# A change to a kernel

A Trainium2 kernel in Tile. Each change is traced through the code before it is run; then its result is given, and at the end why.

## The reference

~~~python
import math
import jax, jax.numpy as jnp
from jax import lax
import numpy as np
D_MODEL = 1024
BATCH = 1
SEQ = 1024
DEPTH = 2
N_MIXERS = 2
N_META = 16
POOL_WINDOWS = (2, 4, 8, 16)
N_POOL_GROUPS = len(POOL_WINDOWS)
POOL_GC = D_MODEL // N_POOL_GROUPS
HEAD_DIM = 64
N_HEADS = D_MODEL // (2 * HEAD_DIM)
V_DIM = 2 * HEAD_DIM
Q_BLOCK = 128
N_BUCKETS = 32
MAX_DISTANCE = 128
D_FF = ((8 * D_MODEL + 3 * 256 - 1) // (3 * 256)) * 256
N_POOL_LAYERS = (DEPTH + 1) // 2
N_ATTN_LAYERS = DEPTH // 2
RMS_EPS = 1e-6
NEG_INF = -1e30
kernel_name = "hybrid_pool_diffattn_swiglu"
def rms_norm(x, g):
    xf = x.astype(jnp.float32)
    y = xf * lax.rsqrt(jnp.mean(xf * xf, axis=-1, keepdims=True) + RMS_EPS)
    return (y * g.astype(jnp.float32)).astype(x.dtype)
def pool_mixer(h, w_groups, scale):
    B, L, D = h.shape
    hf = h.astype(jnp.float32)
    c0 = jnp.concatenate([jnp.zeros((B, 1, D), jnp.float32), jnp.cumsum(hf, axis=1)], axis=1)
    t = jnp.arange(L)
    outs = []
    for g, w in enumerate(POOL_WINDOWS):
        sl = slice(g * POOL_GC, (g + 1) * POOL_GC)
        cg = c0[:, :, sl]
        lead = jnp.concatenate([jnp.zeros((B, w - 1, POOL_GC), jnp.float32), cg[:, : L + 1 - w]], axis=1)
        cnt = jnp.minimum(t + 1, w).astype(jnp.float32)[None, :, None]
        pooled = (cg[:, 1:] - lead) / cnt - hf[:, :, sl]
        outs.append(pooled.astype(h.dtype) @ w_groups[g])
    return jnp.concatenate(outs, axis=-1) * scale
def t5_causal_bucket(rel):
    n = jnp.maximum(rel, 0)
    max_exact = N_BUCKETS // 2
    nf = jnp.maximum(n, max_exact).astype(jnp.float32)
    large = max_exact + (jnp.log(nf / max_exact) / math.log(MAX_DISTANCE / max_exact)
                         * (N_BUCKETS - max_exact)).astype(jnp.int32)
    large = jnp.minimum(large, N_BUCKETS - 1)
    return jnp.where(n < max_exact, n, large)
def diff_attention(h, w_qkv, w_o, lq1, lk1, lq2, lk2, subln_g, rel_bias, lambda_init):
    B, L, D = h.shape
    Lp = ((L + Q_BLOCK - 1) // Q_BLOCK) * Q_BLOCK
    pad = ((0, 0), (0, Lp - L), (0, 0))
    qkv = h @ w_qkv
    q, k, v = jnp.split(qkv, 3, axis=-1)
    q = jnp.pad(q, pad).reshape(B, Lp, N_HEADS, 2, HEAD_DIM).transpose(0, 2, 3, 1, 4)
    k = jnp.pad(k, pad).reshape(B, Lp, N_HEADS, 2, HEAD_DIM).transpose(0, 2, 3, 1, 4)
    v = jnp.pad(v, pad).reshape(B, Lp, N_HEADS, V_DIM).transpose(0, 2, 1, 3).astype(jnp.float32)
    lam = (jnp.exp(jnp.sum(lq1.astype(jnp.float32) * lk1.astype(jnp.float32)))
           - jnp.exp(jnp.sum(lq2.astype(jnp.float32) * lk2.astype(jnp.float32))) + lambda_init)
    scale = 1.0 / math.sqrt(HEAD_DIM)
    kpos = jnp.arange(Lp)
    def block(i):
        q0 = i * Q_BLOCK
        qb = lax.dynamic_slice_in_dim(q, q0, Q_BLOCK, axis=3)
        rel = (q0 + jnp.arange(Q_BLOCK))[:, None] - kpos[None, :]
        bias = rel_bias[t5_causal_bucket(rel)].astype(jnp.float32).transpose(2, 0, 1)
        s = jnp.einsum('bhmqd,bhmkd->bhmqk', qb, k).astype(jnp.float32) * scale + bias[None, :, None]
        s = jnp.where(rel >= 0, s, NEG_INF)
        p = jax.nn.softmax(s, axis=-1)
        a = p[:, :, 0] - lam * p[:, :, 1]
        return jnp.einsum('bhqk,bhkv->bhqv', a, v)
    o = lax.map(block, jnp.arange(Lp // Q_BLOCK))
    o = o.transpose(1, 0, 3, 2, 4).reshape(B, Lp, N_HEADS, V_DIM)[:, :L]
    o = rms_norm(o, subln_g) * (1.0 - lambda_init)
    return o.reshape(B, L, D).astype(h.dtype) @ w_o
def swiglu(h, w_gate, w_up, w_down):
    return (jax.nn.silu(h @ w_gate) * (h @ w_up)) @ w_down
def setup_inputs(seed: int = 0) -> dict:
    key = jax.random.key(seed)
    ks = jax.random.split(key, 20)
    f32 = jnp.float32
    nrm = lambda k, s, sc: jax.random.normal(k, s, f32) * sc
    D, F = D_MODEL, D_FF
    return {
        "x": nrm(ks[0], (BATCH, SEQ, D), 1.0),
        "meta_tokens": nrm(ks[1], (N_META, D), 1.0),
        "rel_bias": nrm(ks[2], (N_BUCKETS, N_HEADS), 0.5),
        "mix_norm_g": 1.0 + nrm(ks[3], (DEPTH, D), 0.05),
        "ffn_norm_g": 1.0 + nrm(ks[4], (DEPTH, D), 0.05),
        "pool_w": nrm(ks[5], (N_POOL_LAYERS, N_POOL_GROUPS, POOL_GC, POOL_GC), POOL_GC ** -0.5),
        "pool_scale": 1.0 + nrm(ks[6], (N_POOL_LAYERS, D), 0.1),
        "attn_w_qkv": nrm(ks[7], (N_ATTN_LAYERS, D, 3 * D), D ** -0.5),
        "attn_w_o": nrm(ks[8], (N_ATTN_LAYERS, D, D), D ** -0.5),
        "lambda_q1": nrm(ks[9], (N_ATTN_LAYERS, HEAD_DIM), 0.1),
        "lambda_k1": nrm(ks[10], (N_ATTN_LAYERS, HEAD_DIM), 0.1),
        "lambda_q2": nrm(ks[11], (N_ATTN_LAYERS, HEAD_DIM), 0.1),
        "lambda_k2": nrm(ks[12], (N_ATTN_LAYERS, HEAD_DIM), 0.1),
        "subln_g": 1.0 + nrm(ks[13], (N_ATTN_LAYERS, V_DIM), 0.05),
        "ffn_w_gate": nrm(ks[14], (DEPTH, D, F), D ** -0.5),
        "ffn_w_up": nrm(ks[15], (DEPTH, D, F), D ** -0.5),
        "ffn_w_down": nrm(ks[16], (DEPTH, F, D), F ** -0.5),
        "final_norm_g": 1.0 + nrm(ks[17], (D,), 0.05),
    }
def reference(x, meta_tokens, rel_bias, mix_norm_g, ffn_norm_g, pool_w, pool_scale,
              attn_w_qkv, attn_w_o, lambda_q1, lambda_k1, lambda_q2, lambda_k2, subln_g,
              ffn_w_gate, ffn_w_up, ffn_w_down, final_norm_g):
    B = x.shape[0]
    meta = jnp.broadcast_to(meta_tokens.astype(x.dtype)[None], (B, N_META, D_MODEL))
    h = jnp.concatenate([meta, x], axis=1)
    for i in range(DEPTH):
        hn = rms_norm(h, mix_norm_g[i])
        j = i // N_MIXERS
        if i % N_MIXERS == 0:
            h = h + pool_mixer(hn, pool_w[j], pool_scale[j])
        else:
            lambda_init = 0.8 - 0.6 * math.exp(-0.3 * i)
            h = h + diff_attention(hn, attn_w_qkv[j], attn_w_o[j], lambda_q1[j], lambda_k1[j],
                                   lambda_q2[j], lambda_k2[j], subln_g[j], rel_bias, lambda_init)
        h = h + swiglu(rms_norm(h, ffn_norm_g[i]), ffn_w_gate[i], ffn_w_up[i], ffn_w_down[i])
    h = rms_norm(h, final_norm_g)
    return h[:, N_META:]
_drawn_inputs = setup_inputs
def setup_inputs(seed=0):
    import zlib
    import numpy as np
    out = dict(_drawn_inputs(seed))
    spreads = {}
    factors = {}
    for name, (base, spread) in spreads.items():
        noise = np.random.default_rng([zlib.crc32(name.encode()), seed]).standard_normal(out[name].shape)
        drawn = base * np.exp(spread * noise) if base else spread * noise
        out[name] = __import__('jax').numpy.asarray(drawn.astype(out[name].dtype))
    for name, factor in factors.items():
        out[name] = (out[name] * factor).astype(out[name].dtype)
    return out
~~~

## The kernel

This version passes the check below. Parts that the changes do not touch are left out, as marked.

~~~python
import math
from contextlib import ExitStack
import numpy as np
import concourse.bass as bass
import concourse.tile as tile
from concourse import mybir
F32 = mybir.dt.float32
F32R = mybir.dt.float32r
AF = mybir.ActivationFunctionType
ALU = mybir.AluOpType
AX = mybir.AxisListType
P = 128
D = 1024
KT = D // P
N_META = 16
SEQ = 1024
L = SEQ + N_META
F = 2816
FT = F // P
NH = 8
HD = 64
WC = (348, 348, 344)
C0 = (0, 348, 696)
NCH = 3
WMAX = 348
HALO = 16
KB = 116
NKB = 9
NBUCK = 32
# ... lines 30 to 33 left out
BW = 240
NU = BW + P - 1
VCOLS = {"mix0": 0, "ffn0": 8, "mix1": 16, "ffn1": 24, "fin": 32, "pscale": 40, "subg": 48}
def kblocks(n):
    return [(b, min(KB, L - b * KB)) for b in range(-(-n // KB))]
class Trunk:
    def __init__(self, ctx, tc, ap):
        self.ctx, self.tc, self.nc, self.ap = ctx, tc, tc.nc, ap
        nc = self.nc
        self.const = ctx.enter_context(tc.tile_pool(name="const", bufs=1))
        self.xnp = ctx.enter_context(tc.tile_pool(name="xnp", bufs=6))
        self.wp = ctx.enter_context(tc.tile_pool(name="wp", bufs=4))
        self.psA = ctx.enter_context(tc.tile_pool(name="psA", bufs=2, space=bass.MemoryType.PSUM))
        self.psB = ctx.enter_context(tc.tile_pool(name="psB", bufs=4, space=bass.MemoryType.PSUM))
        c = self.const
        self.ident = c.tile([P, P], F32, name="ident")
        self.ones = c.tile([P, P], F32, name="ones")
        self.vec = c.tile([P, 49], F32, name="vec")
        self.eps = c.tile([P, 1], F32, name="eps")
# ... lines 53 to 59 stand in the diff
        return self.vec[:, o : o + 1]
    def psb(self, nm):
# ... lines 62 to 75 stand in the diff
        wh, wl = w
        xh, xl = x
# ... lines 78 to 233 stand in the diff
        self.vdram = tc.dram_tile((NH, NU + 1), F32, name="vdram")
        self.lam = c.tile([P, 1], F32, name="lam")
        self.subg = c.tile([P, 1], F32, name="subg")
        with tc.tile_pool(name="su", bufs=1) as su:
            rb = su.tile([NBUCK + 1, NH], F32, name="rb")
            oh = su.tile([NBUCK + 1, NU + 1], F32, name="oh")
# ... lines 240 to 242 left out
            ps = self.psb("ps_bias")
# ... lines 244 to 247 left out
            lv = su.tile([P, 4, HD], F32, name="lv")
            for i in range(4):
                nc.sync.dma_start(lv[:, i, :], ap["lam"][i : i + 1, :].to_broadcast([P, HD]))
            pr = su.tile([P, 2, HD], F32, name="pr")
            nc.vector.tensor_tensor(pr[:, 0, :], lv[:, 0, :], lv[:, 1, :], op=ALU.mult)
            nc.vector.tensor_tensor(pr[:, 1, :], lv[:, 2, :], lv[:, 3, :], op=ALU.mult)
            sm = su.tile([P, 2], F32, name="sm")
            nc.vector.tensor_reduce(sm, pr, op=ALU.add, axis=AX.X)
            ex = su.tile([P, 2], F32, name="ex")
            nc.scalar.activation(ex, sm, AF.Exp)
# ... lines 258 to 264 stand in the diff
        ps = self.psb(f"bflip_{h}")
        self.nc.tensor.matmul(ps[:, :BW], self.flip, raw, start=True, stop=True)
        t = self.ap_pool.tile([P, BW], F32, tag="bias", name=f"bias_{h}")
        self.nc.scalar.copy(t, ps[:, :BW])
        return t
    def attn_prep(self, h):
        s = {"w": {}}
        s["bias"] = self.load_bias(h)
        pl = self.ap_pool
        s["qh"] = pl.tile([P, L], F32R, tag="qh", name=f"qh_{h}")
# ... lines 275 to 281 stand in the diff
        nc, ap = self.nc, self.ap
        wi, c = divmod(step, NCH)
        if c == 0:
            s["w"][wi] = self.load_w(ap["wqkv"][wi * NH + h], self.wp, f"w{wi}_{h}", "w")
        wt = s["w"][wi]
        a = N_META if (wi == 0 and c == 0) else 0
        b = WC[c]
        xh, xl = xn[c]
        ps = self.psb(f"pj_{h}_{wi}_{c}")
        for k in range(KT):
            ww = [t[:, k * P : k * P + P] for t in wt]
            self.mm3(ps[:, : b - a], ww, (xh[:, k, a:b], xl[:, k, a:b]), k == 0, k == KT - 1)
        o, w = C0[c] + a, b - a
        if wi == 0:
            qh, ql = s["qh"][:, o : o + w], s["ql"][:, o : o + w]
            nc.scalar.activation(qh, ps[:, :w], AF.Copy, scale=HD ** -0.5)
            nc.vector.scalar_tensor_tensor(ql, ps[:, :w], HD ** -0.5, qh.bitcast(F32), op0=ALU.mult, op1=ALU.subtract)
        elif wi == 1:
            kh, kl = s["kh"][:, o : o + w], s["kl"][:, o : o + w]
# ... lines 301 to 311 stand in the diff
                vh = s["vhl"][:rows, 3 * c + i0 : 3 * c + i1, 0:P]
                vl = s["vhl"][:rows, 3 * c + i0 : 3 * c + i1, P : 2 * P]
                nc.scalar.copy(vh, pt[:rows, i0:i1, :])
                nc.vector.tensor_tensor(vl, pt[:rows, i0:i1, :], vh.bitcast(F32), op=ALU.subtract)
    def scores(self, h, s, i):
        nc = self.nc
        pl = self.ap_pool
# ... lines 319 to 321 left out
        k0 = n - nk
        nseg = 1 if nk <= 512 else 2
        w = nk // nseg
        if nseg == 1:
            t = self.psa(f"s_{h}_{i}")
            main = [t[:, m : m + 1, :w] for m in range(2)]
        else:
            main = [self.psa(f"s{m}_{h}_{i}")[:, :, :w] for m in range(2)]
        ovf = [self.psb(f"so{m}_{h}")[:, :N_META] for m in range(2)] if k0 else None
        def score(outs, ka, kb):
            for pi, (qq, kk) in enumerate((("qh", "kh"), ("qh", "kl"), ("ql", "kh"))):
                for m in range(2):
                    r = slice(HD * m, HD * m + HD)
                    nc.tensor.matmul(outs[m], s[qq][r, q0 : q0 + P], s[kk][r, ka:kb], start=pi == 0, stop=pi == 2)
        for g in range(nseg):
            score([main[m][:, g, :] for m in range(2)], k0 + g * w, k0 + (g + 1) * w)
        if k0:
            score(ovf, 0, N_META)
        bw = min(BW, n)
        bias = s["bias"][:, BW - bw :]
# ... lines 342 to 352 stand in the diff
                nc.vector.tensor_tensor(nm2[:, 1:2], nm2[:, 0:1], nm, op=ALU.min)
# ... lines 354 to 376 stand in the diff
        ah = self.ap_pool.tile([KB, NKB, P], F32R, tag="ath", name=f"ath_{h}_{i}")
        al = self.ap_pool.tile([KB, NKB, P], F32R, tag="atl", name=f"atl_{h}_{i}")
        for b0 in range(0, len(bl), 4):
            grp = bl[b0 : b0 + 4]
            pt = self.psb(f"at_{h}_{i}_{b0}").rearrange("p (b n) -> p b n", n=P)
            for j, (kb, rows) in enumerate(grp):
                nc.tensor.transpose(pt[:rows, j, :], a[:, kb * KB : kb * KB + rows], self.ident)
            rows = grp[0][1]
            assert all(r == rows for _, r in grp)
# ... lines 386 to 391 stand in the diff
            last = j == len(bl) - 1
            def full(stop):
                nc.tensor.matmul(po[:, : 2 * P], ah[:rows, kb, :], v, start=j == 0, stop=stop)
            def part():
                nc.tensor.matmul(po[:, :P], al[:rows, kb, :], v[:, :P], start=False, stop=False)
            if last:
                part()
                full(True)
            else:
                full(False)
                part()
        nc.scalar.copy(o8[:, i, :], po[:, P : 2 * P])
        nc.vector.tensor_tensor(o8[:, i, :], po[:, :P], o8[:, i, :], op=ALU.add)
        sq = self.sp.tile([P, P], F32, tag="osq", bufs=1, name=f"osq_{h}_{i}")
        nc.scalar.activation(sq, o8[:, i, :], AF.Square, accum_out=ssq[:, i : i + 1])
    def finish_head(self, h, o8, ssq):
        nc = self.nc
        st = self.sp.tile([P, 8], F32, tag="ost", name=f"ost_{h}")
        nc.scalar.activation(st, ssq, AF.Sqrt, bias=self.eps, scale=1.0 / (2 * HD))
# ... lines 411 to 468 stand in the diff
            for m in range(KT):
# ... lines 470 to 476 stand in the diff
    def run(self):
# ... lines 478 to 518 stand in the diff
    large = max_exact + (np.log(nf / np.float32(max_exact)) / np.float32(math.log(MAXDIST / max_exact)) * np.float32(NBUCK - max_exact)).astype(np.int32)
    large = np.minimum(large, NBUCK - 1)
    return np.where(n < max_exact, n, large)
def constants():
    onehot = np.zeros((NBUCK + 1, NU + 1), np.float32)
    delta = (NU - 1 - np.arange(NU)) - (P - 1)
    for x, d in enumerate(delta):
# ... lines 526 to 531 left out
    cnt = np.ones((P, 4, HALO), np.float32)
# ... lines 533 to 543 left out
def kernel(**inputs):
# ... lines 545 to 547 left out
    con = np.ascontiguousarray
# ... lines 549 to 554 left out
    vecs = np.concatenate(
        [gv(v["mix_norm_g"][0]), gv(v["ffn_norm_g"][0]), gv(v["mix_norm_g"][1]), gv(v["ffn_norm_g"][1]),
         gv(v["final_norm_g"]), gv(v["pool_scale"][0]), v["subln_g"][0].reshape(P, 1)], axis=1)
    pw = v["pool_w"][0].reshape(2, 2, 2, P, 2 * P).transpose(0, 3, 1, 2, 4).reshape(2, P, D)
    qkv = v["attn_w_qkv"][0]
    arrs = {
        "x": con(xt),
        "vecs": con(vecs),
        "pw": con(pw),
        "gate": con(np.concatenate([cols(v["ffn_w_gate"][l], FT) for l in range(2)])),
        "up": con(np.concatenate([cols(v["ffn_w_up"][l], FT) for l in range(2)])),
# ... lines 566 to 571 stand in the diff
    arrs.update(constants())
    nc = _bacc.Bacc("TRN2", target_bir_lowering=False, num_devices=1, dynamic_dma_scratch_size=1024)
    arrays, ap = {}, {}
    for name, a in arrs.items():
        arrays[f"in_{name}_dram"] = a
        ap[name] = nc.dram_tensor(f"in_{name}_dram", a.shape, mybir.dt.from_np(a.dtype), kind="ExternalInput").ap()
    ap["out"] = nc.dram_tensor("out_0_dram", (D, SEQ), F32, kind="ExternalOutput").ap()
# ... lines 579 to 582 left out
~~~

## The check

Each version is built for the chip and then run in the instruction-level simulator with its race detector on. The run must end, and the outputs must be finite and agree with the reference within bounds. A version can fail by a data race, a semaphore race, a deadlock, NaN or inf, wrong values, a read of memory that it has not written, or a refusal by the build. The simulator fills memory that was never written with NaN and refuses most reads of bytes that still belong to an earlier tile. Tile gives a tile its slot at its first write; tiles of one tag take their slots in the order in which the code first writes them, while other ready work may be reordered; a deadlock over slots is found when the kernel is built. The race detector takes semaphore waits and drains, with what follows from them, as order. Queue order serves between TensorE's matmuls and transposes, except in the row-tile case below; on another engine it does not order a compute instruction's write after an earlier compute instruction's read, whatever the distance. It also counts as data races, when nothing orders them, two engines on one PSUM bank and 32-partition quadrant, reads included; two matmuls from different row tiles of one tiling mode into one bank and quadrant; and two Pool instructions in which different Q7 cores both read or both write the same 16 partitions, the cores being counted from each operand's start partition. A wait on an engine's compute instruction covers its earlier compute instructions. Most reads of SBUF or PSUM bytes last written under another tensor's name are refused, padding included.

## Change 1, to the kernel above

~~~diff
--- before.py
+++ after.py
@@ -53,7 +53,6 @@
         self.flip = c.tile([P, P], F32, name="flip")
         nc.vector.memset(self.ones, 1.0)
         nc.vector.memset(self.eps, EPS)
-        nc.sync.dma_start(self.vec, ap["vecs"])
         self.hs = None
     def gcol(self, nm, k):
         o = VCOLS[nm] + k
@@ -62,14 +61,15 @@
         return self.psB.tile([P, 512], F32, tag="b", name=nm)
     def psa(self, nm):
         return self.psA.tile([P, 2, 512], F32, tag="a", name=nm)
-    def load_w(self, src, pool, nm, tag):
-        nc = self.nc
-        raw = self.wp.tile([P, D], F32, tag="raw", bufs=3, name=f"raw_{nm}")
+    def load_w(self, src, pool, nm, tag, eng=None):
+        nc = self.nc
+        eng = eng or nc.vector
+        raw = self.wp.tile([P, D], F32, tag="raw", bufs=2, name=f"raw_{nm}")
         nc.sync.dma_start(raw, src)
         wh = pool.tile([P, D], F32R, tag=f"{tag}h", name=f"{nm}_h")
         wl = pool.tile([P, D], F32R, tag=f"{tag}l", name=f"{nm}_l")
         nc.scalar.copy(wh, raw)
-        nc.vector.tensor_tensor(wl, raw, wh.bitcast(F32), op=ALU.subtract)
+        eng.tensor_tensor(wl, raw, wh.bitcast(F32), op=ALU.subtract)
         return wh, wl
     def mm3(self, out, w, x, first, last):
         nc = self.nc
@@ -78,156 +78,173 @@
         nc.tensor.matmul(out, wh, xh, start=first, stop=False)
         nc.tensor.matmul(out, wh, xl, start=False, stop=False)
         nc.tensor.matmul(out, wl, xh, start=False, stop=last)
-    def rstd(self, h, a, b, nm):
+    def rstd(self, h, a, b, nm, how="pool"):
         nc = self.nc
         w = b - a
+        ps = self.psb(f"ms_{nm}")
         acc = self.tp.tile([P, WMAX], F32, tag="acc", name=f"acc_{nm}")
+        eng = nc.vector if how == "dve" else nc.gpsimd
         for k in range(KT):
-            sq = self.tp.tile([P, WMAX], F32, tag="sq", name=f"sq_{nm}_{k}")
+            sq = self.tp.tile([P, WMAX], F32, tag="sq", bufs=3, name=f"sq_{nm}_{k}")
             nc.scalar.activation(sq[:, :w], h[:, k, a:b], AF.Square)
-            if k == 0:
+            if how == "pe":
+                nc.tensor.matmul(ps[:, :w], self.ones, sq[:, :w], start=k == 0, stop=k == KT - 1)
+            elif k == 0:
                 prev = sq
             elif k == 1:
-                nc.vector.tensor_tensor(acc[:, :w], prev[:, :w], sq[:, :w], op=ALU.add)
+                eng.tensor_tensor(acc[:, :w], prev[:, :w], sq[:, :w], op=ALU.add)
             else:
-                nc.vector.tensor_tensor(acc[:, :w], acc[:, :w], sq[:, :w], op=ALU.add)
-        ps = self.psb(f"ms_{nm}")
-        nc.tensor.matmul(ps[:, :w], self.ones, acc[:, :w], start=True, stop=True)
+                eng.tensor_tensor(acc[:, :w], acc[:, :w], sq[:, :w], op=ALU.add)
+        if how != "pe":
+            nc.tensor.matmul(ps[:, :w], self.ones, acc[:, :w], start=True, stop=True)
         nc.scalar.activation(acc[:, :w], ps[:, :w], AF.Sqrt, bias=self.eps, scale=1.0 / D)
         r = self.tp.tile([P, WMAX], F32, tag="rstd", name=f"rstd_{nm}")
         nc.vector.reciprocal(r[:, :w], acc[:, :w])
         return r
-    def norm_split(self, h, c, a, b, g, nm):
+    def norm_split(self, h, c, a, b, g, nm, how="pool", npool=3):
         nc = self.nc
         w = b - a
-        r = self.rstd(h, a, b, nm)
+        r = self.rstd(h, a, b, nm, how)
         xh = self.xnp.tile([P, KT, WMAX + HALO], F32R, tag="xx", name=f"xh_{nm}")
         xl = self.xnp.tile([P, KT, WMAX + HALO], F32R, tag="xx", name=f"xl_{nm}")
         for k in range(KT):
-            t = self.tp.tile([P, WMAX], F32, tag="sq", name=f"xt_{nm}_{k}")
+            t = self.tp.tile([P, WMAX], F32, tag="sq", bufs=3, name=f"xt_{nm}_{k}")
             nc.vector.scalar_tensor_tensor(t[:, :w], h[:, k, a:b], self.gcol(g, k), r[:, :w], op0=ALU.mult, op1=ALU.mult)
             nc.scalar.copy(xh[:, k, a:b], t[:, :w])
-            nc.vector.tensor_tensor(xl[:, k, a:b], t[:, :w], xh[:, k, a:b].bitcast(F32), op=ALU.subtract)
+            eng = nc.gpsimd if (k % 2 == 1 and k // 2 < npool) else nc.vector
+            eng.tensor_tensor(xl[:, k, a:b], t[:, :w], xh[:, k, a:b].bitcast(F32), op=ALU.subtract)
         return xh, xl
     def new_h(self, nm):
         return [self.hp.tile([P, KT, WMAX], F32, tag=f"h{c}", name=f"h{c}_{nm}") for c in range(NCH)]
     def open_ffn_pools(self, ctx):
         tc = self.tc
-        self.hp = ctx.enter_context(tc.tile_pool(name="hp", bufs=1))
-        self.dp = ctx.enter_context(tc.tile_pool(name="dp", bufs=4))
-        self.fp = ctx.enter_context(tc.tile_pool(name="fp", bufs=8))
-        self.tp = ctx.enter_context(tc.tile_pool(name="tp", bufs=2))
-    def pool_mixer(self):
-        nc, ap = self.nc, self.ap
-        pw = []
-        for j in range(2):
-            pw.append(self.load_w(ap["pw"][j], self.wp, f"pw{j}", "w"))
-        prev = None
-        xn = []
-        with self.tc.tile_pool(name="mx", bufs=2) as mx:
-            for c in range(NCH):
-                w = WC[c]
-                h = self.hs[c]
-                r = self.rstd(h, 0, w, f"m0{c}")
-                hr = self.xnp.tile([P, KT, WMAX + HALO], F32, tag="xx", name=f"hr_{c}")
-                if c == 0:
-                    nc.gpsimd.memset(hr[:, :, :HALO], 0.0)
-                else:
-                    nc.gpsimd.tensor_copy(hr[:, :, :HALO], prev[:, :, WC[c - 1] : WC[c - 1] + HALO])
-                for k in range(KT):
-                    nc.vector.scalar_tensor_tensor(hr[:, k, HALO : HALO + w], h[:, k, :w], self.gcol("mix0", k), r[:, :w], op0=ALU.mult, op1=ALU.mult)
-                prev = hr
-                for g in range(4):
-                    win = 2 << g
-                    src = hr[:, 2 * g : 2 * g + 2, :]
-                    lo = 0
-                    s = 1
-                    while s < win:
-                        dst = mx.tile([P, 2, WMAX + HALO], F32, tag="ws", name=f"ws_{c}_{g}_{s}")
-                        lo += s
-                        nc.vector.tensor_tensor(dst[:, :, lo : HALO + w], src[:, :, lo : HALO + w], src[:, :, lo - s : HALO + w - s], op=ALU.add)
-                        src = dst
-                        s *= 2
-                    if c == 0:
-                        nc.gpsimd.tensor_tensor(
-                            src[:, :, HALO : HALO + HALO],
-                            src[:, :, HALO : HALO + HALO],
-                            self.cnt[:, g : g + 1, :].to_broadcast([P, 2, HALO]),
-                            op=ALU.mult,
-                        )
-                    ps_ = []
-                    for kk in range(2):
-                        k = 2 * g + kk
-                        t = self.tp.tile([P, WMAX], F32, tag="sq", name=f"pt_{c}_{k}")
-                        nc.vector.scalar_tensor_tensor(t[:, :w], src[:, kk, HALO : HALO + w], 1.0 / win, hr[:, k, HALO : HALO + w], op0=ALU.mult, op1=ALU.subtract)
-                        ph = self.fp.tile([P, WMAX], F32R, tag="ah", name=f"ph_{c}_{k}")
-                        pl = self.fp.tile([P, WMAX], F32R, tag="al", name=f"pl_{c}_{k}")
-                        nc.scalar.copy(ph[:, :w], t[:, :w])
-                        nc.vector.tensor_tensor(pl[:, :w], t[:, :w], ph[:, :w].bitcast(F32), op=ALU.subtract)
-                        ps_.append((ph[:, :w], pl[:, :w]))
-                    wv = [t.rearrange("p (g k n) -> p g k n", g=2, k=2) for t in pw[g // 2]]
-                    for mm in range(2):
-                        m = 2 * g + mm
-                        ps = self.psb(f"pm_{c}_{m}")
-                        for kk in range(2):
-                            ww = [t[:, g % 2, kk, mm * P : mm * P + P] for t in wv]
-                            self.mm3(ps[:, :w], ww, ps_[kk], kk == 0, kk == 1)
-                        nc.vector.scalar_tensor_tensor(h[:, m, :w], ps[:, :w], self.gcol("pscale", m), h[:, m, :w], op0=ALU.mult, op1=ALU.add)
-                xn.append(self.norm_split(h, c, 0, w, "ffn0", f"f0{c}"))
-        return xn
-    def ffn(self, l, xn, rng, nf=2):
+        self.hp = ctx.enter_context(tc.tile_pool(name="hp", bufs=1, reuse_waits="tile"))
+        self.dp = ctx.enter_context(tc.tile_pool(name="dp", bufs=4, reuse_waits="tile"))
+        self.fp = ctx.enter_context(tc.tile_pool(name="fp", bufs=8, reuse_waits="tile"))
+        self.tp = ctx.enter_context(tc.tile_pool(name="tp", bufs=2, reuse_waits="tile"))
+    def mix_chunk(self, c, mx, pw):
+        nc = self.nc
+        w = WC[c]
+        h = self.hs[c]
+        r = self.rstd(h, 0, w, f"m0{c}", "pe" if c == 0 else "pool")
+        hr = self.xnp.tile([P, KT, WMAX + HALO], F32, tag="xx", name=f"hr_{c}")
+        if c == 0:
+            nc.gpsimd.memset(hr[:, :, :HALO], 0.0)
+        else:
+            nc.gpsimd.tensor_copy(hr[:, :, :HALO], self.prev_hr[:, :, WC[c - 1] : WC[c - 1] + HALO])
+        self.prev_hr = hr
+        for g in range(4):
+            win = 2 << g
+            for k in (2 * g, 2 * g + 1):
+                nc.vector.scalar_tensor_tensor(hr[:, k, HALO : HALO + w], h[:, k, :w], self.gcol("mix0", k), r[:, :w], op0=ALU.mult, op1=ALU.mult)
+            hg = hr[:, 2 * g : 2 * g + 2, :]
+            src = hg
+            lo = 0
+            s = 1
+            while s < win:
+                dst = mx.tile([P, 2, WMAX + HALO], F32, tag="ws", name=f"ws_{c}_{g}_{s}")
+                lo += s
+                nc.vector.tensor_tensor(dst[:, :, lo : HALO + w], src[:, :, lo : HALO + w], src[:, :, lo - s : HALO + w - s], op=ALU.add)
+                src = dst
+                s *= 2
+            if c == 0:
+                nc.gpsimd.tensor_tensor(
+                    src[:, :, HALO : HALO + HALO],
+                    src[:, :, HALO : HALO + HALO],
+                    self.cnt[:, g : g + 1, :].to_broadcast([P, 2, HALO]),
+                    op=ALU.mult,
+                )
+            nc.vector.scalar_tensor_tensor(src[:, :, HALO : HALO + w], src[:, :, HALO : HALO + w], 1.0 / win, hg[:, :, HALO : HALO + w], op0=ALU.mult, op1=ALU.subtract)
+            pp = []
+            for kk in range(2):
+                k = 2 * g + kk
+                t = src[:, kk, HALO : HALO + w]
+                ph = self.fp.tile([P, WMAX], F32R, tag="ah", name=f"ph_{c}_{k}")
+                pl = self.fp.tile([P, WMAX], F32R, tag="al", name=f"pl_{c}_{k}")
+                nc.scalar.copy(ph[:, :w], t)
+                eng = nc.gpsimd if kk else nc.vector
+                eng.tensor_tensor(pl[:, :w], t, ph[:, :w].bitcast(F32), op=ALU.subtract)
+                pp.append((ph[:, :w], pl[:, :w]))
+            wv = [t.rearrange("p (g k n) -> p g k n", g=2, k=2) for t in pw[g // 2]]
+            for mm in range(2):
+                m = 2 * g + mm
+                ps = self.psb(f"pm_{c}_{m}")
+                for kk in range(2):
+                    ww = [t[:, g % 2, kk, mm * P : mm * P + P] for t in wv]
+                    self.mm3(ps[:, :w], ww, pp[kk], kk == 0, kk == 1)
+                nc.vector.scalar_tensor_tensor(h[:, m, :w], ps[:, :w], self.gcol("pscale", m), h[:, m, :w], op0=ALU.mult, op1=ALU.add)
+    def ffn(self, l, get_xn, rng, done, nf=2):
         nc, ap = self.nc, self.ap
         chunks = [list(range(i, min(i + nf, FT))) for i in range(0, FT, nf)]
+        xn = [None] * NCH
+        acts, down = {}, {}
+        def phase_a(f, c, g, u):
+            a, b = rng[c]
+            w = b - a
+            xh, xl = xn[c]
+            ps = self.psa(f"gu_{l}_{f}_{c}")
+            for s, wt in ((0, g), (1, u)):
+                for k in range(KT):
+                    ww = [t[:, k * P : k * P + P] for t in wt]
+                    self.mm3(ps[:, s, :w], ww, (xh[:, k, a:b], xl[:, k, a:b]), k == 0, k == KT - 1)
+            st = self.tp.tile([P, WMAX], F32, tag="silu", name=f"s_{l}_{f}_{c}")
+            nc.scalar.activation(st[:, :w], ps[:, 0, :w], AF.Silu)
+            at = self.tp.tile([P, WMAX], F32, tag="act", name=f"a_{l}_{f}_{c}")
+            nc.vector.tensor_tensor(at[:, :w], ps[:, 1, :w], st[:, :w], op=ALU.mult)
+            ah = self.fp.tile([P, WMAX], F32R, tag="ah", name=f"ah_{l}_{f}_{c}")
+            al = self.fp.tile([P, WMAX], F32R, tag="al", name=f"al_{l}_{f}_{c}")
+            nc.scalar.copy(ah[:, :w], at[:, :w])
+            nc.vector.tensor_tensor(al[:, :w], at[:, :w], ah[:, :w].bitcast(F32), op=ALU.subtract)
+            acts[f, c] = (ah[:, :w], al[:, :w])
+        def phase_b(j, fs, c):
+            a, b = rng[c]
+            w = b - a
+            h = self.hs[c]
+            for m in range(KT):
+                ps = self.psb(f"y_{l}_{j}_{c}_{m}")
+                for i, f in enumerate(fs):
+                    ww = [t[:, m * P : m * P + P] for t in down[f]]
+                    self.mm3(ps[:, :w], ww, acts[f, c], i == 0, i == len(fs) - 1)
+                nc.vector.tensor_tensor(h[:, m, a:b], h[:, m, a:b], ps[:, :w], op=ALU.add)
+        def load_gu(f):
+            return (
+                self.load_w(ap["gate"][l * FT + f], self.wp, f"g{l}_{f}", "w"),
+                self.load_w(ap["up"][l * FT + f], self.wp, f"u{l}_{f}", "w"),
+            )
+        def load_d(f):
+            down[f] = self.load_w(ap["down"][l * FT + f], self.dp, f"d{l}_{f}", "d")
         for j, fs in enumerate(chunks):
-            down = {}
-            acts = {}
-            def phase_a(f, c, g, u):
-                a, b = rng[c]
-                w = b - a
-                xh, xl = xn[c]
-                ps = self.psa(f"gu_{l}_{f}_{c}")
-                for s, wt in ((0, g), (1, u)):
-                    for k in range(KT):
-                        ww = [t[:, k * P : k * P + P] for t in wt]
-                        self.mm3(ps[:, s, :w], ww, (xh[:, k, a:b], xl[:, k, a:b]), k == 0, k == KT - 1)
-                st = self.tp.tile([P, WMAX], F32, tag="silu", name=f"s_{l}_{f}_{c}")
-                nc.scalar.activation(st[:, :w], ps[:, 0, :w], AF.Silu)
-                at = self.tp.tile([P, WMAX], F32, tag="act", name=f"a_{l}_{f}_{c}")
-                nc.vector.tensor_tensor(at[:, :w], ps[:, 1, :w], st[:, :w], op=ALU.mult)
-                ah = self.fp.tile([P, WMAX], F32R, tag="ah", name=f"ah_{l}_{f}_{c}")
-                al = self.fp.tile([P, WMAX], F32R, tag="al", name=f"al_{l}_{f}_{c}")
-                nc.scalar.copy(ah[:, :w], at[:, :w])
-                nc.vector.tensor_tensor(al[:, :w], at[:, :w], ah[:, :w].bitcast(F32), op=ALU.subtract)
-                acts[f, c] = (ah[:, :w], al[:, :w])
-            if j == 0:
-                ws = {}
+            first, last = j == 0, j == len(chunks) - 1
+            if first or last:
+                if first:
+                    xn[0] = get_xn(0)
+                ws = {f: load_gu(f) for f in fs}
                 for f in fs:
-                    ws[f] = (
-                        self.load_w(ap["gate"][l * FT + f], self.wp, f"g{l}_{f}", "w"),
-                        self.load_w(ap["up"][l * FT + f], self.wp, f"u{l}_{f}", "w"),
-                    )
-                for f in fs:
-                    down[f] = self.load_w(ap["down"][l * FT + f], self.dp, f"d{l}_{f}", "d")
+                    load_d(f)
+            if first:
+                for c in range(NCH):
+                    if c:
+                        xn[c] = get_xn(c)
+                    for f in fs:
+                        phase_a(f, c, *ws[f])
+                    phase_b(j, fs, c)
+            elif last:
                 for c in range(NCH):
                     for f in fs:
                         phase_a(f, c, *ws[f])
+                    if c:
+                        phase_b(j, fs, c - 1)
+                        done(c - 1)
+                phase_b(j, fs, NCH - 1)
+                done(NCH - 1)
             else:
                 for f in fs:
-                    g = self.load_w(ap["gate"][l * FT + f], self.wp, f"g{l}_{f}", "w")
-                    u = self.load_w(ap["up"][l * FT + f], self.wp, f"u{l}_{f}", "w")
-                    down[f] = self.load_w(ap["down"][l * FT + f], self.dp, f"d{l}_{f}", "d")
+                    ws = load_gu(f)
+                    load_d(f)
                     for c in range(NCH):
-                        phase_a(f, c, g, u)
-            for c in range(NCH):
-                a, b = rng[c]
-                w = b - a
-                for m in range(KT):
-                    ps = self.psb(f"y_{l}_{j}_{c}_{m}")
-                    for i, f in enumerate(fs):
-                        ww = [t[:, m * P : m * P + P] for t in down[f]]
-                        self.mm3(ps[:, :w], ww, acts[f, c], i == 0, i == len(fs) - 1)
-                    h = self.hs[c]
-                    nc.vector.tensor_tensor(h[:, m, a:b], h[:, m, a:b], ps[:, :w], op=ALU.add)
+                        phase_a(f, c, *ws)
+                for c in range(NCH):
+                    phase_b(j, fs, c)
     def setup_bias(self):
         nc, ap, tc = self.nc, self.ap, self.tc
         c = self.const
@@ -258,7 +275,7 @@
             nc.vector.scalar_tensor_tensor(self.lam, ex[:, 0:1], LAMBDA_INIT, ex[:, 1:2], op0=ALU.add, op1=ALU.subtract)
             nc.vector.tensor_scalar(self.subg, self.gcol("subg", 0), 1.0 - LAMBDA_INIT, None, op0=ALU.mult)
     def load_bias(self, h):
-        raw = self.ap_pool.tile([P, BW], F32, tag="vt", bufs=1, name=f"braw_{h}")
+        raw = self.ap_pool.tile([P, BW], F32, tag="vt", bufs=2, name=f"braw_{h}")
         base = self.vdram[h : h + 1, :BW]
         src = bass.AP(tensor=base.tensor, offset=base.offset, ap=[[1, P], [1, BW]])
         self.nc.sync.dma_start(raw, src)
@@ -275,7 +292,6 @@
         s["ql"] = pl.tile([P, L], F32R, tag="ql", name=f"ql_{h}")
         s["kh"] = pl.tile([P, L], F32R, tag="kh", name=f"kh_{h}")
         s["kl"] = pl.tile([P, L], F32R, tag="kl", name=f"kl_{h}")
-        s["vt"] = pl.tile([P, L], F32, tag="vt", bufs=1, name=f"vt_{h}")
         s["vhl"] = pl.tile([KB, NKB, 2 * P], F32R, tag="vhl", name=f"vhl_{h}")
         return s
     def proj_step(self, h, s, xn, step):
@@ -301,11 +317,12 @@
             nc.scalar.copy(kh, ps[:, :w])
             nc.vector.tensor_tensor(kl, ps[:, :w], kh.bitcast(F32), op=ALU.subtract)
         else:
-            nc.scalar.copy(s["vt"][:, o : o + w], ps[:, :w])
+            vt = self.ap_pool.tile([P, WMAX], F32, tag="vt", bufs=2, name=f"vt_{h}_{c}")
+            nc.scalar.copy(vt[:, :w], ps[:, :w])
             pt = self.psb(f"vtr_{h}_{c}").rearrange("p (b n) -> p b n", n=P)
             bl = kblocks(L)[3 * c : 3 * c + 3]
             for i, (kb, rows) in enumerate(bl):
-                nc.tensor.transpose(pt[:rows, i, :], s["vt"][:, kb * KB : kb * KB + rows], self.ident)
+                nc.tensor.transpose(pt[:rows, i, :], vt[:, i * KB : i * KB + rows], self.ident)
             full = 3 if c < 2 else 2
             parts = [(0, full, KB)] + ([(2, 3, L - 8 * KB)] if c == 2 else [])
             for i0, i1, rows in parts:
@@ -342,11 +359,13 @@
         negm = self.sp.tile([P, 2], F32, tag="negm", name=f"negm_{h}_{i}")
         ssum = self.sp.tile([P, 2], F32, tag="ssum", name=f"ssum_{h}_{i}")
         E = []
-        for m in range(2):
+        rs = self.sp.tile([P, 2], F32, tag="rs", name=f"rs_{h}_{i}")
+        E = [None, None]
+        for m in (1, 0):
             tail = main[m][:, nseg - 1, w - bw : w]
             nc.vector.tensor_tensor(tail, tail, bias, op=ALU.add)
-            nc.vector.tensor_reduce(negm[:, m : m + 1], main[m], op=ALU.max, axis=AX.XY, negate=True)
             nm = negm[:, m : m + 1]
+            nc.vector.tensor_reduce(nm, main[m], op=ALU.max, axis=AX.XY, negate=True)
             if k0:
                 nm2 = self.sp.tile([P, 2], F32, tag="nm2", name=f"nm2_{h}_{m}")
                 nc.vector.tensor_reduce(nm2[:, 0:1], ovf[m], op=ALU.max, axis=AX.X, negate=True)
@@ -354,23 +373,24 @@
                 nm = nm2[:, 1:2]
             e = pl.tile([P, NKB * KB], F32, tag=f"e{m}", name=f"e{m}_{h}_{i}")
             ev = e[:, k0:n].rearrange("p (g w) -> p g w", g=nseg)
-            nc.scalar.activation(ev, main[m], AF.Exp, bias=nm, accum_out=ssum[:, m : m + 1])
+            sm = ssum[:, m : m + 1]
+            nc.scalar.activation(ev, main[m], AF.Exp, bias=nm, accum_out=sm)
             if k0:
                 s2 = self.sp.tile([P, 1], F32, tag="s2", name=f"s2_{h}_{m}")
                 nc.scalar.activation(e[:, :k0], ovf[m], AF.Exp, bias=nm, accum_out=s2)
-                nc.vector.tensor_tensor(ssum[:, m : m + 1], ssum[:, m : m + 1], s2, op=ALU.add)
-            E.append(e)
-        rs = self.sp.tile([P, 2], F32, tag="rs", name=f"rs_{h}_{i}")
-        nc.vector.reciprocal(rs, ssum)
-        nc.vector.tensor_tensor(rs[:, 1:2], rs[:, 1:2], self.lam, op=ALU.mult)
-        nc.gpsimd.tensor_scalar(E[1][:, :n], E[1][:, :n], rs[:, 1:2], 1.0, op0=ALU.mult, op1=ALU.mult)
+                nc.vector.tensor_tensor(sm, sm, s2, op=ALU.add)
+            nc.vector.reciprocal(rs[:, m : m + 1], sm)
+            if m:
+                nc.vector.tensor_tensor(rs[:, 1:2], rs[:, 1:2], self.lam, op=ALU.mult)
+                nc.gpsimd.tensor_scalar(e[:, :n], e[:, :n], rs[:, 1:2], 1.0, op0=ALU.mult, op1=ALU.mult)
+            E[m] = e
         nc.vector.scalar_tensor_tensor(E[0][:, :n], E[0][:, :n], rs[:, 0:1], E[1][:, :n], op0=ALU.mult, op1=ALU.subtract)
         nb = -(-n // KB)
         end = min(nb * KB, L)
         if end > n:
             nc.gpsimd.memset(E[0][:, n:end], 0.0)
         return E[0]
-    def attend(self, h, s, i, a, o8, ssq):
+    def flip_a(self, h, i, a):
         nc = self.nc
         n = N_META + P * (i + 1)
         bl = kblocks(n)
@@ -386,6 +406,11 @@
             hv = ah[:rows, b0 : b0 + len(grp), :]
             nc.scalar.copy(hv, pt[:rows, : len(grp), :])
             nc.vector.tensor_tensor(al[:rows, b0 : b0 + len(grp), :], pt[:rows, : len(grp), :], hv.bitcast(F32), op=ALU.subtract)
+        return ah, al
+    def attend(self, h, s, i, aa, o8, ssq):
+        nc = self.nc
+        ah, al = aa
+        bl = kblocks(N_META + P * (i + 1))
         po = self.psb(f"o_{h}_{i}")
         for j, (kb, rows) in enumerate(bl):
             v = s["vhl"][:rows, kb, :]
@@ -411,58 +436,115 @@
         r8 = self.sp.tile([P, 8], F32, tag="r8", name=f"r8_{h}")
         nc.vector.reciprocal(r8, st)
         nc.gpsimd.tensor_tensor(o8, o8, r8.unsqueeze(2).to_broadcast([P, 8, P]), op=ALU.mult)
-        oh = self.ap_pool.tile([P, SEQ], F32R, tag="oh", bufs=1, name=f"oh_{h}")
-        ol = self.ap_pool.tile([P, SEQ], F32R, tag="ol", bufs=1, name=f"ol_{h}")
+        return o8
+    def store_head(self, h, o8, ox, rng):
+        nc = self.nc
+        if ox is None:
+            oh = self.ap_pool.tile([P, SEQ], F32R, tag="oh", bufs=1, name=f"oh_{h}")
+            ol = self.ap_pool.tile([P, SEQ], F32R, tag="ol", bufs=1, name=f"ol_{h}")
         for j in range(2):
             pt = self.psb(f"ot_{h}_{j}")
             for t in range(4):
                 nc.tensor.transpose(pt[:, t * P : t * P + P], o8[:, 4 * j + t, :], self.ident)
-            hv = oh[:, 512 * j : 512 * j + 512]
-            nc.scalar.activation(hv, pt, AF.Copy, scale=self.subg)
-            nc.vector.scalar_tensor_tensor(ol[:, 512 * j : 512 * j + 512], pt, self.subg, hv.bitcast(F32), op0=ALU.mult, op1=ALU.subtract)
-        nc.sync.dma_start(self.odram[h, 0], oh.bitcast(F32))
-        nc.sync.dma_start(self.odram[h, 1], ol.bitcast(F32))
-    def attention(self, xn):
+            lo, hi = 512 * j, 512 * j + 512
+            if ox is None:
+                pieces = [(lo, hi, oh[:, lo:hi], ol[:, lo:hi])]
+            else:
+                pieces = []
+                for c in range(NCH):
+                    a, b = rng[c]
+                    o = C0[c] + a - N_META
+                    p0, p1 = max(lo, o), min(hi, o + b - a)
+                    if p0 < p1:
+                        pieces.append((p0, p1, *[t[:, NH - 1, a + p0 - o : a + p1 - o] for t in ox[c]]))
+            for p0, p1, hv, lv in pieces:
+                src = pt[:, p0 - lo : p1 - lo]
+                nc.scalar.activation(hv, src, AF.Copy, scale=self.subg)
+                nc.vector.scalar_tensor_tensor(lv, src, self.subg, hv.bitcast(F32), op0=ALU.mult, op1=ALU.subtract)
+        if ox is None:
+            nc.sync.dma_start(self.odram[h, 0], oh.bitcast(F32))
+            nc.sync.dma_start(self.odram[h, 1], ol.bitcast(F32))
+    def load_ox(self, c, rng):
+        nc = self.nc
+        a, b = rng[c]
+        o = C0[c] + a - N_META
+        pair = []
+        for hl in range(2):
+            t = self.xnp.tile([P, KT, WMAX + HALO], F32R, tag="xx", name=f"ox_{c}_{hl}")
+            for h0, h1 in ((0, 6), (6, 7)):
+                nc.sync.dma_start(t[:, h0:h1, a:b].bitcast(F32), self.odram[h0:h1, hl, :, o : o + b - a].rearrange("h p n -> p h n"))
+            pair.append(t)
+        return pair
+    def wo_early(self, m, ox, rng):
+        nc = self.nc
+        a, b = rng[0]
+        w = b - a
+        wt = self.load_w(self.ap["wo"][m], self.wp, f"woe_{m}", "w", nc.gpsimd)
+        hx = self.ap_pool.tile([P, WMAX], F32, tag="hx", name=f"hx_{m}")
+        nc.sync.dma_start(hx[:, :w], self.hdram[0, :, m, a:b])
+        ps = self.psb(f"woe_{m}")
+        for k in range(NH - 1):
+            ww = [t[:, k * P : k * P + P] for t in wt]
+            self.mm3(ps[:, :w], ww, [t[:, k, a:b] for t in ox], k == 0, k == NH - 2)
+        nc.vector.tensor_tensor(hx[:, :w], hx[:, :w], ps[:, :w], op=ALU.add)
+        nc.sync.dma_start(self.hdram[0, :, m, a:b], hx[:, :w])
+    def attention(self, xn, rng):
         tc = self.tc
         self.odram = tc.dram_tile((NH, 2, P, SEQ), F32, name="odram")
-        with tc.tile_pool(name="att", bufs=2) as apool, tc.tile_pool(name="att_s", bufs=4) as sp:
+        with tc.tile_pool(name="att", bufs=2, reuse_waits="tile") as apool, tc.tile_pool(name="att_s", bufs=4, reuse_waits="tile") as sp:
             self.ap_pool, self.sp = apool, sp
             cur = self.attn_prep(0)
-            for st in range(9):
-                self.proj_step(0, cur, xn, st)
+            for c in range(NCH):
+                for wi in range(3):
+                    self.proj_step(0, cur, xn, wi * NCH + c)
+            a = self.scores(0, cur, 0)
+            pend = None
+            ox = None
             for h in range(NH):
                 nxt = self.attn_prep(h + 1) if h + 1 < NH else None
                 o8 = apool.tile([P, 8, P], F32, tag="o8", name=f"o8_{h}")
                 ssq = sp.tile([P, 8], F32, tag="ssq", name=f"ssq_{h}")
-                a = self.scores(h, cur, 0)
                 for i in range(8):
+                    if i < 7:
+                        an = self.scores(h, cur, i + 1)
+                    elif nxt is not None:
+                        an = self.scores(h + 1, nxt, 0)
+                    aa = self.flip_a(h, i, a)
                     if nxt is not None:
                         self.proj_step(h + 1, nxt, xn, i)
-                    an = self.scores(h, cur, i + 1) if i < 7 else None
-                    self.attend(h, cur, i, a, o8, ssq)
+                        if i == 7:
+                            self.proj_step(h + 1, nxt, xn, 8)
+                    elif i >= 2:
+                        if i == 2:
+                            ox = [self.load_ox(c, rng) for c in range(NCH)]
+                        self.wo_early(i - 2, ox[0], rng)
+                    self.attend(h, cur, i, aa, o8, ssq)
                     a = an
-                if nxt is not None:
-                    self.proj_step(h + 1, nxt, xn, 8)
+                    if i == 1 and pend is not None:
+                        self.store_head(*pend, None, rng)
                 self.finish_head(h, o8, ssq)
+                pend = (h, o8)
                 cur = nxt
-    def out_proj(self, rng):
+            for m in (6, 7):
+                self.wo_early(m, ox[0], rng)
+            self.store_head(*pend, ox, rng)
+        return ox
+    def wo_tail(self, ox, rng):
         nc, ap = self.nc, self.ap
+        wr = self.load_w(ap["wo7"], self.wp, "wo7", "w")
+        a, b = rng[0]
+        w = b - a
+        for m in range(KT):
+            ps = self.psb(f"wot_{m}")
+            self.mm3(ps[:, :w], [t[:, m * P : m * P + P] for t in wr], [t[:, NH - 1, a:b] for t in ox[0]], True, True)
+            h = self.hs[0]
+            nc.vector.tensor_tensor(h[:, m, a:b], h[:, m, a:b], ps[:, :w], op=ALU.add)
+        xn = [self.norm_split(self.hs[0], 0, a, b, "ffn1", "f10")]
         ws = []
         for m in range(KT):
             pool, tag = (self.wp, "w") if m < 4 else (self.dp, "d")
             ws.append(self.load_w(ap["wo"][m], pool, f"wo_{m}", tag))
-        xs = []
-        for c in range(NCH):
-            a, b = rng[c]
-            o = C0[c] + a - N_META
-            pair = []
-            for hl in range(2):
-                t = self.xnp.tile([P, KT, WMAX + HALO], F32R, tag="xx", name=f"ox_{c}_{hl}")
-                nc.sync.dma_start(t[:, :, a:b].bitcast(F32), self.odram[:, hl, :, o : o + b - a].rearrange("h p n -> p h n"))
-                pair.append(t)
-            xs.append(pair)
-        xn = []
-        for c in range(NCH):
+        for c in range(1, NCH):
             a, b = rng[c]
             w = b - a
             h = self.hs[c]
@@ -470,7 +552,7 @@
                 ps = self.psb(f"wo_{c}_{m}")
                 for k in range(KT):
                     ww = [t[:, k * P : k * P + P] for t in ws[m]]
-                    self.mm3(ps[:, :w], ww, [t[:, k, a:b] for t in xs[c]], k == 0, k == KT - 1)
+                    self.mm3(ps[:, :w], ww, [t[:, k, a:b] for t in ox[c]], k == 0, k == KT - 1)
                 nc.vector.tensor_tensor(h[:, m, a:b], h[:, m, a:b], ps[:, :w], op=ALU.add)
             xn.append(self.norm_split(h, c, a, b, "ffn1", f"f1{c}"))
         return xn
@@ -478,41 +560,51 @@
         nc, tc, ap = self.nc, self.tc, self.ap
         full = [(0, w) for w in WC]
         tail = [(N_META, WC[0]), (0, WC[1]), (0, WC[2])]
-        hdram = tc.dram_tile((NCH, P, KT, WMAX), F32, name="hdram")
+        self.hdram = hdram = tc.dram_tile((NCH, P, KT, WMAX), F32, name="hdram")
         with ExitStack() as fctx:
             self.open_ffn_pools(fctx)
             self.hs = self.new_h("0")
-            for c in range(NCH):
+            def load_x(c):
                 src = ap["x"][:, KT * C0[c] : KT * (C0[c] + WC[c])].rearrange("p (k n) -> p k n", k=KT)
-                nc.sync.dma_start(self.hs[c][:, :, : WC[c]], src)
+                for k0 in (0, 4):
+                    nc.sync.dma_start(self.hs[c][:, k0 : k0 + 4, : WC[c]], src[:, k0 : k0 + 4, :])
             self.cnt = self.const.tile([P, 4, HALO], F32, name="cnt")
+            load_x(0)
+            nc.sync.dma_start(self.vec, ap["vecs"])
             nc.sync.dma_start(self.cnt, ap["cnt"])
+            pw = [self.load_w(ap["pw"][j], self.dp, f"pw{j}", "d") for j in range(2)]
+            load_x(1)
+            load_x(2)
             nc.sync.dma_start(self.ident, ap["ident"])
             nc.sync.dma_start(self.flip, ap["flip"])
-            xn = self.pool_mixer()
-            self.ffn(0, xn, full)
-            xn = []
-            for c in range(NCH):
-                xn.append(self.norm_split(self.hs[c], c, 0, WC[c], "mix1", f"m1{c}"))
-                nc.sync.dma_start(hdram[c, :, :, : WC[c]], self.hs[c][:, :, : WC[c]])
+            with tc.tile_pool(name="mx", bufs=2) as mx:
+                def get_xn(c):
+                    self.mix_chunk(c, mx, pw)
+                    return self.norm_split(self.hs[c], c, 0, WC[c], "ffn0", f"f0{c}", "pe" if c == 0 else "pool")
+                xn = [None] * NCH
+                def done(c):
+                    xn[c] = self.norm_split(self.hs[c], c, 0, WC[c], "mix1", f"m1{c}")
+                    nc.sync.dma_start(hdram[c, :, :, : WC[c]], self.hs[c][:, :, : WC[c]])
+                self.ffn(0, get_xn, full, done)
             self.setup_bias()
-        self.attention(xn)
+        ox = self.attention(xn, tail)
         with ExitStack() as fctx:
             self.open_ffn_pools(fctx)
             self.hs = self.new_h("1")
             for c in range(NCH):
                 nc.sync.dma_start(self.hs[c][:, :, : WC[c]], hdram[c, :, :, : WC[c]])
-            xn = self.out_proj(tail)
-            self.ffn(1, xn, tail)
-            for c in range(NCH):
+            xn1 = self.wo_tail(ox, tail)
+            def final(c):
                 a, b = tail[c]
                 w = b - a
                 h = self.hs[c]
-                r = self.rstd(h, a, b, f"fin{c}")
+                r = self.rstd(h, a, b, f"fin{c}", "dve")
                 o = C0[c] + a - N_META
                 for k in range(KT):
                     nc.vector.scalar_tensor_tensor(h[:, k, a:b], h[:, k, a:b], self.gcol("fin", k), r[:, :w], op0=ALU.mult, op1=ALU.mult)
-                nc.sync.dma_start(ap["out"].rearrange("(k p) n -> p k n", p=P)[:, :, o : o + w], h[:, :, a:b])
+                    if k % 2:
+                        nc.sync.dma_start(ap["out"].rearrange("(k p) n -> p k n", p=P)[:, k - 1 : k + 1, o : o + w], h[:, k - 1 : k + 1, a:b])
+            self.ffn(1, lambda c: xn1[c], tail, final)
 def t5_bucket(n):
     max_exact = NBUCK // 2
     nf = np.maximum(n, max_exact).astype(np.float32)
@@ -566,6 +658,7 @@
         "down": con(v["ffn_w_down"].reshape(2 * FT, P, D)),
         "wqkv": cols(qkv, 3 * NH),
         "wo": cols(v["attn_w_o"][0], KT),
+        "wo7": con(v["attn_w_o"][0][(NH - 1) * P :]),
         "lam": con(np.concatenate([v["lambda_q1"], v["lambda_k1"], v["lambda_q2"], v["lambda_k2"]])),
         "rel_bias": con(v["rel_bias"]),
     }
~~~

### Trace

1. The diff, hunk by hunk.
 - `__init__` drops the `vec` DMA; `run` issues it.
 - `load_w` gains `eng`; tag `raw` goes from 3 slots to 2.
 - `rstd` gains `how` (PE, Pool or DVE sum); tag `sq` gets 3 slots.
 - `norm_split` sends the `xl` subtraction for k = 1, 3, 5 to Pool.
 - The FFN pools get `reuse_waits="tile"`.
 - `pool_mixer` becomes `mix_chunk`, in place in `ws`, with `pw` in tag `d`.
 - `ffn` takes `get_xn` and `done` and reorders its first and last chunks.
 - `vt` shrinks to one chunk, 2 slots.
 - `scores` runs m = 1, then 0; `flip_a` leaves `attend`.
 - `store_head`, `load_ox`, `wo_early`, `wo_tail` and input `wo7` are new; `hdram` is rewritten for chunk 0.
 - `final` stores two k rows at a time.

2. `vec`. Its first reader is `self.gcol("mix0", k)` in `mix_chunk`, called inside `ffn`, after `nc.sync.dma_start(self.vec, ap["vecs"])`. `ident`, `flip` and `cnt` are also loaded before `ffn`. Every reader has its writer first, under the same name.

3. `rstd`. With "pe", k=0 has start and k=7 has stop into one `ms` bank; `acc` is first written by the Sqrt from `ps`. With "pool", k=0 keeps `prev`, k=1 writes `acc`, and k=2..7 accumulate. `prev` and the current `sq` need two of the three slots. Pool touches only SBUF here, and every operand starts at partition 0, so each Q7 core stays on its own 16 partitions. PSUM is read by ScalarE only.

4. `xx`, 6 slots, layer 0. hr_0, xh0, xl0, hr_1, xh1, xl1 fill it. hr_2 needs hr_0, whose last read is the halo copy into hr_1. xh2 needs hr_1, last read by hr_2's halo copy. xl2 needs hr_2, last read inside `mix_chunk(2)`, before `norm_split`. Six live tiles result, and nothing waits on later code.
 In the last chunk, `done(0)` follows `phase_a(f, 1)`; chunk 0's pair was last read in `phase_a(f, 0)`, so two slots come free. `done(1)` and `done(2)` follow the same way. The `xn` filled by `done` is `run`'s list, not `ffn`'s.

5. The weight tags have 4 slots each. Can `d` stick? pw0, pw1, d0, d1 fill it; d2 of chunk j=1 needs pw0, released by `mix_chunk(2)`, earlier in the code. `w`: the four gate/up tiles last through all three c of the first chunk; `mix_chunk` takes none from `w`, and j=1 waits on earlier matmuls. `ah`/`al`: the mixer writes 8 per chunk, consumed at once; the first chunk then holds 2 until `phase_b`. Middle chunks hold 6, and any wait is on an earlier `phase_b` or on the mixer's matmuls. No cycle.

6. The window sums. For g=3: lo = 1, 3, 7, 15, each step reading from `lo - s`, where the source begins. The last step reads from column 7 of the s=4 result. The in-place step overwrites columns 16 onward only, with the same index for read and write. For g=0 `src` is `ws`, never `hg`, so `hr` stays intact. `ws` has 2 slots, and each wait is on the previous group's `ph`/`pl` readers. hr's halo takes `prev_hr` columns w to w+16, the last 16 tokens. Tile orders Pool's `cnt` multiply before the DVE step.

7. `vt`. 3·KB = 348, so block 3c+i begins at C0[c] + 116i, hence `i * KB` locally. For c=2 the last slice is 232 to 344, and 344 columns are written. The index is right, and nothing unwritten is read.

8. Scores one step ahead. At i=7, `scores(h + 1, nxt, 0)` precedes steps 7 and 8. Does it read unwritten q or k? Steps 0–2 are q, 3–5 are k, 6–8 are v; steps 0–6 were issued at i=0..6. Only v is incomplete, and `attend(h+1, 0)` comes after both steps.
 e0 has 2 slots: e0 of i+1 takes the slot of i−1, whose reader `flip_a(i-1)` is earlier. qh of h+1 needs qh of h−1, last used by `scores(h-1, 7)`. vhl of h+1 needs `attend(h-1, 7)`. All earlier. psA (2×2 banks) and psB (4) fill eight banks; each tile's consumers need nothing later.
 In the m loop, `rs[:, 1:2]` is finished and used by Pool while DVE fills `rs[:, 0:1]`; both columns are written before the final read.

9. The delayed store. `o8` of h lives until `store_head` at i=1 of h+1, and only o8 of h+1 is written meanwhile: two slots suffice. Head 6 is stored at h=7, i=1, before `load_ox` at i=2.
 At that load, does `xx` have six free slots? The last reader of mix1's `xn` is `proj_step(7, …, 8)` during h=6. Yes.
 `load_ox` fills rows 0–6; row 7 comes from `store_head(7)`: j=0 gives 0–332 into chunk 0 at 16–348 and 332–512 into chunk 1 at 0–180; j=1 gives 180–348 and chunk 2's 0–344. All 1024 tokens are covered. `wo_early` reads only k=0..6.

10. `wo_early` and `wo_tail`. m=0..5 run at i=2..7, and 6 and 7 after the loop. Each loads `hdram[0,:,m,16:348]`, adds seven heads, and stores it back. hs[0] loads `hdram` later, and Tile follows that DRAM tile; the Trainium skill's DMA page asks for completion waits between dependent DMAs, which Tile emits from that dependency. `wo7` is rows 896–1023, [128, 1024], contraction index on partitions, so `wr[:, m*P:m*P+P]` adds head 7 once. Chunks 1 and 2 use all eight heads.
 ox[0] is last read before norm `f10` takes its slots; ox[1] and ox[2] likewise.

11. Space. FFN phase in bytes: xnp 69,888; wp 40,960; hp 33,408; dp 32,768; fp 22,272; tp 15,312; mx 5,824; constants about 2,200: near 222,632. Attention: xnp 69,888; wp 40,960; att 1,920+33,280+18,432+2,784+16,704+18,432+8,192+8,192+2,784 = 110,720; small tiles about 3,800: near 225,368 of 229,376 less 1,024 of scratch. Against the passing version, raw gives back 4,096 and vt 1,376, while hx adds 2,784: 2,688 less. The FFN phase also falls, by 4,096 − 1,392. Both fit.

12. Operands. Pool now writes F32R tiles from F32 SBUF inputs; the Trainium skill bars Pool from PSUM, and none of these operands is there. `reuse_waits="tile"` is an argument whose builder code is not printed; by name it narrows waits at pool reuse to tiles. The verdict does not rest on guessing at it. `final` stores rows k−1 and k after both are written; its sums run on DVE.

13. Weighing. No step ended in a fault. The riskiest new access is the `hdram` read-modify-write followed by the hs[0] load, closed by Tile's tracking of that DRAM tile; next is `load_ox` taking all six `xx` slots, closed by `proj_step(h + 1, nxt, xn, 8)` at h=6. The remaining doubt is the unseen pool argument. The forecast is a pass.

Verdict before the run: it passes the check (chance of passing: 83 in 100).

### Result

The version passed the check.

## Why change 1 passed

A near version produced NaN or inf:

~~~text
NonfiniteError: odram_7289 has 42496 nan elements, 100%
~~~

From that version to this one:

~~~diff
--- before.py
+++ after.py
@@ -515,7 +515,7 @@
                         if i == 7:
                             self.proj_step(h + 1, nxt, xn, 8)
-                    elif i == 1:
-                        ox = [self.load_ox(c, rng) for c in range(NCH)]
                     elif i >= 2:
+                        if i == 2:
+                            ox = [self.load_ox(c, rng) for c in range(NCH)]
                         self.wo_early(i - 2, ox[0], rng)
                     self.attend(h, cur, i, aa, o8, ssq)
~~~

The riskiest order is head 6's trip through DRAM. `load_ox` reads `odram` rows `(0, 6)` and `(6, 7)`. Row 6 is written only by `store_head(6)`, which is postponed: it runs at the end of `i == 1` of `h == 7`, under `if i == 1 and pend is not None`.

The call under `if i == 2:` therefore comes after that store in program order. Tile, which tracks read-after-write dependencies from that order, makes the load wait for the store. Row 7 is never loaded; `store_head(*pend, ox, rng)` writes it into `ox` directly.

The near version called `load_ox` under `elif i == 1:`, in the same trip but above `store_head(*pend, None, rng)`. Row 6 was then read before any write to it, and the later store could be ordered only after the read. The message fits: 42496 is 128 × 332, one row of chunk 0, whose range `(N_META, WC[0])` is 332 columns wide, and all of it is NaN. The read is likely the `(6, 7)` piece of `ox_0_0`; the message names only `odram`.

The rule comes from the code and the message: a dependency follows the order in which the code is written, and unwritten memory holds NaN. What stale DRAM would hold on a chip was not run.

The trace in hindsight. The forecast was right. Step 9 decided it: "Head 6 is stored at h=7, i=1, before `load_ox` at i=2" is the order that the near version broke. One clause of step 6 is false: not every wait for a `ws` slot is on the previous group's `ph`/`pl` readers. For g=2 and g=3 the third and later tiles take the slot of a tile of the same group, whose last reader is that group's own earlier add; the waits are still all on earlier code, so the forecast does not change. Recounted: the attention sum 225,368, the FFN sum 222,632, the saving of 2,688, and the 1024 tokens of the pieces all hold. Step 13 named the `hdram` rewrite and the six `xx` slots as riskiest; the near run points instead to row 6 of `odram`, a matter of data and not of slots. Step 12 reads `reuse_waits="tile"` by its name, a guess at builder code not printed; the pass settles that the build accepts it and that no race or deadlock was reported here.

To carry over. When a change postpones a store to a DRAM tile by a loop trip, find each load of that row and check that it comes after the store in program order. Slots being free for the load says nothing about its data.
